# Hybrid block: RWKV recurrence plus sparse attention, projected and normalised

A Trainium2 kernel in Tile, and a series of changes to it. Each change is traced through the code, then its result is given.

The kernel walks the list `FM` of projection pieces; each piece is accumulated on the tensor engine from high and low float32r parts of weights and input, lands in one of two `ppool` PSUM banks or in one of six `banks`, and is evacuated by `evacuate`. Between projections, `progress` advances Python generators in named lanes: the RWKV blocks, the chain `solve`, the attention heads and the gates. `Pool` hands out PSUM banks and SBUF units of `arena_` while the code is traced, and dependency tracking on `banks_` and `arena_` orders each new user after the old one. Larger tiles share tags of `rp` with one slot each, so a later tile such as the zb store takes the slot of `waS` once every reader of `waS` has run. Weights rotate through the tags wr, wh and wl, and `pace` and `behind` add scheduling edges.

## The inputs

The reference program's inputs, by name, type and shape:

~~~text
x: float32 [1, 256, 2048]
pre_norm_g: float32 [1, 2048]
w_in: float32 [1, 2048, 7832]
rel_bias_table: float32 [32, 8]
cmp_pos_k: float32 [1, 32, 128]
cmp_pos_v: float32 [1, 32, 128]
cmp_k_w1: float32 [1, 4096, 128]
cmp_k_w2: float32 [1, 128, 128]
cmp_v_w1: float32 [1, 4096, 128]
cmp_v_w2: float32 [1, 128, 128]
rwkv_mu: float32 [1, 3200]
rwkv_w0: float32 [1, 1024]
rwkv_w2: float32 [1, 64, 1024]
rwkv_a0: float32 [1, 1024]
rwkv_a2: float32 [1, 64, 1024]
rwkv_k_k: float32 [1, 1024]
rwkv_k_a: float32 [1, 1024]
rwkv_r_k: float32 [1, 16, 64]
rwkv_ln_w: float32 [1, 1024]
rwkv_ln_b: float32 [1, 1024]
w_out: float32 [1, 2048, 2048]
post_norm_g: float32 [1, 2048]
~~~

## The kernel

This version passes the check below. Parts that the changes do not touch are left out, as marked.

~~~python
import math
from collections import deque
from contextlib import ExitStack, contextmanager
import numpy as np
import concourse.bass as bass
import concourse.tile as tile
from concourse import mybir
from concourse._compat import with_exitstack
F32 = mybir.dt.float32
F32R = mybir.dt.float32r
AF = mybir.ActivationFunctionType
ALU = mybir.AluOpType
P = 128
T = 256
D = 2048
NK = D // P
EPS = 1e-6
GN_EPS = 64e-5
DECAY = 0.5 * math.exp(-0.5)
SCALE = 128 ** -0.5
NEG = -1.0e30
C_Q, C_KC, C_VC, C_KS, C_VS, C_KW, C_VW, C_G, C_ZA = 0, 1024, 1280, 1536, 1792, 2048, 2304, 2560, 2584
C_R, C_K, C_V, C_WA, C_ZB = 3608, 4632, 5656, 6680, 6808
def _rwkv(h):
    return [(n, i) for m in (4 * h, 4 * h + 2) for n, i in (("k", m), ("k", m + 1), ("r", m), ("v", m), ("r", m + 1),
                                                            ("v", m + 1))]
_KV = [(n, i) for n in ("kc", "vc", "ks", "kw") for i in range(2)]
FM = [("wa", 0)] + _rwkv(0) + _KV
N_PRE_TM = len(FM) + 16
FM += _rwkv(1) + [("q", i) for i in range(8)]
FM += [("z" + n, i) for n in "ab" for i in range(8)]
BASE = {"wa": C_WA, "k": C_K, "r": C_R, "v": C_V, "kc": C_KC, "vc": C_VC, "ks": C_KS, "kw": C_KW,
        "q": C_Q, "zb": C_ZB, "za": C_ZA}
TMK = [0, 3, 6, 9, 12, 14, 16]
V_MU, V_G, V_W0, V_A0, V_KK, V_KA, V_RK, V_LNW, V_LNB = 0, 25, 41, 49, 57, 65, 73, 81, 89
NV = 97
K_ID, K_BO, K_CM, K_GM, K_Q, K_SM = 0, 128, 256, 384, 512, 544
NCONST = 800
N_SWITCH = 20
N_FIRST = 4
N_EARLY = 7
NA = 3
UNITS = 66
NSMALL = 2912
REST = 40.0
NLAST = 4
NHR = 4
NWARM = 11
NPP = 2
ZLAT = 1.0
GLAT = 1.5
CWLAT = 2.5
NL = 2
class Pool:
    def __init__(self, view, n, clock):
        self.view, self.clock = view, clock
        self.since = [0.0] * n
        self.busy = [False] * n
    def find(self, k, step=1):
        best = None
        for a in range(0, len(self.busy) - k + 1, step):
            if not any(self.busy[a:a + k]):
                beside = (a > 0 and self.busy[a - 1]) + (a + k < len(self.busy) and self.busy[a + k])
                late = max(0.0, max(self.since[a:a + k]) + REST - self.clock[0])
                key = (late, -beside if k < 3 else 0, a if k >= 3 else -a)
                if best is None or key < best[0]:
                    best = (key, a)
        return None if best is None else best[1]
    def take(self, k, step=1):
        a = self.find(k, step)
        self.busy[a:a + k] = [True] * k
        return Slot(self, a, k)
class Slot:
    def __init__(self, pool, a, k):
        self.pool, self.a, self.k = pool, a, k
        self.ap = pool.view(a, k)
    def __getitem__(self, i):
        return self.ap[i]
    def free(self, after=2.0):
        p = self.pool
        for j in range(self.a, self.a + self.k):
            p.busy[j] = False
            p.since[j] = p.clock[0] + after
class Kept:
    def __init__(self, ap):
        self.ap = ap
    def __getitem__(self, i):
        return self.ap[i]
    def free(self, after=0.0):
        pass
@with_exitstack
def hybrid_block(ctx: ExitStack, tc: tile.TileContext, xT, xtok, wfm, wtm, wout, vecs, gpost, lora, table,
                 onehot, consts, pos, cw1, cw2, out):
    nc = tc.nc
    PE, DVE, ACT, POOL, SP = nc.tensor, nc.vector, nc.scalar, nc.gpsimd, nc.sync
    cp = ctx.enter_context(tc.tile_pool(name="cp", bufs=1))
    wp = ctx.enter_context(tc.tile_pool(name="wp", bufs=4))
    rp = ctx.enter_context(tc.tile_pool(name="rp", bufs=1))
    tp = ctx.enter_context(tc.tile_pool(name="tp", bufs=2))
    dp = ctx.enter_context(tc.tile_pool(name="dp", bufs=2, space=bass.MemoryType.DRAM))
    ps = ctx.enter_context(tc.tile_pool(name="ps", bufs=1, space=bass.MemoryType.PSUM))
    level = {"fetch": 0, "chain": 1000000, "evac": 2000000, "rwkv": 3000000, "mix": 4000000, "proj": 5000000}
    @contextmanager
    def at(name):
        old, tc.cur_priority = tc.cur_priority, level[name]
        try:
            yield
        finally:
            level[name], tc.cur_priority = tc.cur_priority, old
    tc.cur_priority = level["mix"]
    now = [0.0]
    def mm(o, lhsT, rhs, **kw):
        n = 1
        for d_ in rhs.shape[1:]:
            n *= d_
        now[0] += n * (1 if rhs.dtype == F32R else 4) / 2400.0
        last[0] = PE.matmul(o, lhsT, rhs, **kw)
        if fresh[0]:
            fresh[0] = False
            behind(last[0], lastproj[0])
    last = [None]
    fresh, lastproj = [False], [None]
    def pace(ins, to=None):
        tc.add_manual_dep(ins.ins, (to or last[0]).ins.name,
                          mybir.DependencyInfo(mybir.DependencyClass.Sync, mybir.DependencyReason.DATA),
                          reason="pace")
    def behind(ins, prev):
        if prev is not None:
            tc.add_manual_dep(ins.ins, prev.ins.name,
                              mybir.DependencyInfo(mybir.DependencyClass.NoSync, mybir.DependencyReason.SCHED_ONLY),
                              reason="order")
        return ins
    def mms(calls, name="chain"):
        prev = None
        with at(name):
            for o, lhsT, rhs, kw in calls:
                mm(o, lhsT, rhs, **kw)
                prev = behind(last[0], prev)
    def transpose(o, i, idn):
        now[0] += 0.11
        ins = PE.transpose(out=o, in_=i, identity=idn)
        if fresh[0]:
            fresh[0] = False
            behind(ins, lastproj[0])
    small_ = cp.tile([P, NSMALL], F32, name="small")
    used = [0]
    def small(n):
        used[0] += n
        assert used[0] <= NSMALL
        return small_[:, used[0] - n:used[0]]
    arena_ = cp.tile([P, UNITS * T], F32, name="arena")
    arena = Pool(lambda a, k: arena_[:, a * T:(a + k) * T], UNITS, now)
    banks_ = ps.tile([P, 8, 512], F32, name="banks")
    banks = Pool(lambda a, k: banks_[:, NPP + a, :] if k == 1 else banks_[:, NPP + a:NPP + a + k, :], 8 - NPP, now)
    ppool = Pool(lambda a, k: banks_[:, a, :], NPP, now)
    def sb(k=1):
        while arena.find(k) is None:
            yield lambda: arena.find(k) is not None
        return arena.take(k)
    def bank():
        while banks.find(1) is None:
            yield lambda: banks.find(1) is not None
        return banks.take(1)
    def bank21():
        while banks.find(2, 2) is None or banks.busy.count(False) < 3:
            yield lambda: banks.find(2, 2) is not None and banks.busy.count(False) >= 3
        return banks.take(2, 2), banks.take(1)
    def bank2():
        while banks.find(2, 2) is None:
            yield lambda: banks.find(2, 2) is not None
        return banks.take(2, 2)
    lanes = {n: deque() for n in ("stage", "chain", "rwkv", "blk0", "blk1", "nsa0", "nsa1", "gate")}
    rank = {"stage": "rwkv", "chain": "chain", "rwkv": "rwkv", "blk0": "rwkv", "blk1": "rwkv", "nsa0": "mix", "nsa1": "mix",
            "gate": "mix"}
    running = {n: [0.0, None, 0.0] for n in lanes}
    def step(n):
        q, st = lanes[n], running[n]
        fresh[0] = n in ("chain","blk0","blk1","rwkv")
        try:
            with at(rank[n]):
                y = next(q[0])
            if callable(y):
                st[1] = y
            else:
                st[0], st[1] = now[0] + y, None
        except StopIteration:
            q.popleft()
            st[1] = None
    def can(n):
        return lanes[n] and (running[n][1] is None or running[n][1]())
    def progress():
        go = True
        lastproj[0] = last[0]
        while go:
            go = False
            for n in lanes:
                if can(n) and running[n][0] <= now[0]:
                    step(n)
                    go = True
                    break
        fresh[0] = False
    def wait():
        due = [running[n][0] for n in lanes if can(n)]
        assert due
        now[0] = max(now[0], min(due))
        progress()
    def until(cond):
        while not cond():
            wait()
    def pick(pool, k, step_=1):
        until(lambda: pool.find(k, step_) is not None)
        return pool.take(k, step_)
    def vcol(base, m):
        return vec[:, base + m:base + m + 1]
    xs_ = [cp.tile([P, NK // 2, 2, T], F32R, tag=f"X{q + 1}", name=f"xs{q}") for q in range(2)]
    xHL = [xs_[k // 8][:, k % 8].rearrange("p a t -> p (a t)") for k in range(NK)]
    xH, xL = [v[:, 0:T] for v in xHL], [v[:, T:2 * T] for v in xHL]
    xr = rp.tile([P, NK, T], F32, tag="GR", name="xr")
    vec = small(NV)
    epsT = small(2)
    rn = small(16)
    warm = small(2)
    idle = pick(arena, 1)
    with at("fetch"):
        ACT.dma_start(vec, vecs)
# ... lines 226 to 234 left out
    def load_raw(src, shape, name):
        raw = wp.tile(shape, F32, tag="wr", name="r" + name, bufs=4)
        SP.dma_start(raw, src)
        return raw, shape, name
    def cast(raw, shape, name):
        L = spare.pop(name, None)
        if L is None:
            L = wp.tile(shape, F32R, tag="wl", name="l" + name, bufs=3)
        H = wp.tile(shape, F32R, tag="wh", name="h" + name, bufs=4)
        ACT.activation(H, raw, AF.Copy)
        DVE.tensor_tensor(L, raw, H.bitcast(F32), op=ALU.subtract)
        return H, L
    def weights(j, hf):
        return wfm[j, :, 8 * hf:8 * hf + 8, :], [P, 8, P], f"f{j}{hf}_"
# ... lines 249 to 263 left out
    def fetch():
        if queue:
            with at("fetch"):
                ready.append(cast(*load_raw(*queue.pop(0))))
    def take():
        while queue and len(ready) < 4:
            fetch()
        return ready.pop(0)
    with at("fetch"):
        loads = [queue.pop(0) for j in range(N_FIRST)]
        raws = [wp.tile(sh, F32, tag="wr", name="r" + n, bufs=4) for _, sh, n in loads]
        def fetch_x(k0, k1):
            SP.dma_start(xr[:, k0:k1, :], xT[:, k0:k1, :])
        def fetch_w(j, q):
            SP.dma_start(raws[j][:, 4 * q:4 * q + 4, :], loads[j][0][:, 4 * q:4 * q + 4, :])
# ... lines 279 to 295 left out
        Hs = [wp.tile([P, 8, P], F32R, tag="wh", name="h" + n, bufs=4) for _, _, n in loads]
        Ls = [wp.tile([P, 8, P], F32R, tag="wl", name="l" + n, bufs=3) if j < 3 else
              rp.tile([P, 8, P], F32R, tag="KT", name="l" + n) for j, (_, _, n) in enumerate(loads)]
        def cast_w(j, q):
            s = slice(4 * q, 4 * q + 4)
            ACT.activation(Hs[j][:, s, :], raws[j][:, s, :], AF.Copy)
            DVE.tensor_tensor(Ls[j][:, s, :], raws[j][:, s, :], Hs[j][:, s, :].bitcast(F32), op=ALU.subtract)
        def cast_x(ks):
            for k in ks:
                g = vec[:, V_G + k:V_G + k + 1]
                if k % 4 < 3 or k < 4:
                    ACT.activation(xH[k], xr[:, k, :], AF.Copy, scale=g)
                else:
                    POOL.tensor_scalar(xH[k], xr[:, k, :], g, None, op0=ALU.mult)
                DVE.scalar_tensor_tensor(xL[k], xr[:, k, :], g, xH[k].bitcast(F32), op0=ALU.mult,
                                         op1=ALU.subtract)
# ... lines 312 to 319 left out
    def second():
        for raw, _, shape, name in later:
            with at("fetch"):
                ready.append(cast(raw.ap.rearrange("p (k t) -> p k t", k=8), shape, name))
            raw.free(1.0)
    def half_piece(pt, hf, beside=False):
        H, L = take()
# ... lines 327 to 364 left out
    def proj(j):
        beside = j >= N_SWITCH
        if j in (N_SWITCH - 2, N_SWITCH):
            if beside:
                renewed(1)
            for i in range(2):
                first.append(pick(banks if beside else ppool, 1))
                half_piece(first[i], 0, beside)
            if not beside:
                renewed(0)
        pt = first.popleft() if first else None
        if pt is None:
            pt = early.popleft() if early else pick(ppool, 1)
            half_piece(pt, 0, beside)
        half_piece(pt, 1, beside)
        marks.append(last[0])
        return pt
    ident = cst[:, K_ID:K_ID + P]
    bones = cst[:, K_BO:K_BO + P]
    cmat = cst[:, K_CM:K_CM + P]
    bonr = cp.tile([P, P], F32R, name="bonr")
    ACT.activation(bonr, bones, AF.Copy)
    idr = cp.tile([P, P], F32R, name="idr")
    ACT.activation(idr, ident, AF.Copy)
    gmask = cst[:, K_GM:K_GM + P]
    qsum = cst[:, K_Q:K_Q + 32]
    smask = cst[:, K_SM:K_SM + T]
    rst = small(2)
    rbc = small(T)
    ones = small(P)
    POOL.memset(ones, 1.0)
    def row_statistics():
        with at("fetch"):
            xts = pick(arena, 16)
            xt = xts.ap.rearrange("p (i c) -> p i c", i=2)
            part = small(8).rearrange("p (i c) -> p i c", i=2)
            for i in range(2):
                for q in range(2):
                    pace(SP.dma_start(xt[:, i, 1024 * q:1024 * q + 1024],
                                      xtok[i * P:(i + 1) * P, 1024 * q:1024 * q + 1024]), marks[0])
            for i in range(2):
                for q in range(4):
                    xq = xt[:, i, 512 * q:512 * q + 512]
                    ACT.activation(xq, xq, AF.Square, accum_out=part[:, i, q:q + 1])
            xts.free(1.0)
            DVE.tensor_reduce(out=rst, in_=part, axis=mybir.AxisListType.X, op=ALU.add)
            ACT.activation(rst, rst, AF.Sqrt, bias=epsT[:, 0:1], scale=1.0 / D)
            DVE.reciprocal(rst, rst)
            dg = pick(arena, 1)
            for i in range(2):
                DVE.tensor_scalar(dg[:, i * P:i * P + P], ident, rst[:, i:i + 1], None, op0=ALU.mult)
            rps = pick(banks, 1)
            mm(rps[:, 0:T], ones, dg[:], start=True, stop=True)
            DVE.tensor_copy(rbc, rps[:, 0:T])
            dg.free(1.0)
            rps.free(1.0)
    staged = []
    def stage():
        for q in range(2):
            xs = yield from sb(8)
            xv = xs.ap.rearrange("p (k t) -> p k t", k=8)
            pace(SP.dma_start(xv, xT[:, 8 * q:8 * q + 8, :]))
            yield 4.0
            for k in range(8):
                DVE.scalar_tensor_tensor(xv[:, k, :], xv[:, k, :], vcol(V_G, 8 * q + k), rbc, op0=ALU.mult,
                                         op1=ALU.mult)
                yield 1.0
            staged.append((xs, xv))
    def renewed(q):
        until(lambda: len(staged) > q)
        xs, xv = staged[q]
        with at("fetch"):
            for k in (0, 4):
                ACT.activation(xs_[q][:, k:k + 4, 0, :], xv[:, k:k + 4, :], AF.Copy)
                DVE.tensor_tensor(xs_[q][:, k:k + 4, 1, :], xv[:, k:k + 4, :],
                                  xs_[q][:, k:k + 4, 0, :].bitcast(F32), op=ALU.subtract)
        xs.free(3.0)
    omu, w0h, ka1, ka2 = small(25), small(16), small(8), small(8)
    DVE.tensor_scalar(omu, vec[:, V_MU:V_MU + 25], -1.0, 1.0, op0=ALU.mult, op1=ALU.add)
    DVE.tensor_scalar(w0h, vec[:, V_W0:V_W0 + 16], 0.5, None, op0=ALU.mult)
    DVE.tensor_scalar(ka2, vec[:, V_KA:V_KA + 8], 0.5, None, op0=ALU.mult)
    DVE.tensor_scalar(ka1, vec[:, V_KA:V_KA + 8], -0.5, 1.0, op0=ALU.mult, op1=ALU.add)
    lorS = rp.tile([P, 2, 1024], F32R, tag="lorS", name="lorS")
    waS = rp.tile([P, 4, T], F32R, tag="waS", name="waS")
    def lora_split():
        raw = yield from sb(4)
        pace(SP.dma_start(raw[:], lora), marks[-1])
        yield 3.0
        for a in range(2):
            s, o = slice(64 * a, 64 * a + 64), slice(64 - 64 * a, 128 - 64 * a)
            ACT.activation(lorS[s, a, :], raw[s], AF.Copy)
            DVE.tensor_tensor(lorS[o, a, :], raw[s], lorS[s, a, :].bitcast(F32), op=ALU.subtract)
        raw.free(4.0)
        yield 1.0
    def wa_split(wa):
        ACT.activation(wa[0:64, :], wa[0:64, :], AF.Tanh)
        for a in range(2):
            s = slice(64 * a, 64 * a + 64)
            for o in (slice(0, 64), slice(64, 128)):
                ACT.activation(waS[o, a, :], wa[s], AF.Copy)
            for o in (slice(0, 64), slice(64, 128)):
                DVE.tensor_tensor(waS[o, 2 + a, :], wa[s], waS[s, a, :].bitcast(F32), op=ALU.subtract)
        wa.free(3.0)
        yield 3.0
    mix, asked = [None, None], [False, False]
    def mix_tile(q):
        if asked[q]:
            yield lambda: mix[q] is not None
        else:
            asked[q] = True
            mix[q] = (yield from sb(8)).ap.rearrange("p (m t) -> p m t", m=8)
    bscr = dp.tile([8, P * 384], F32, name="bscr", bufs=1)
    def bias_rows():
# ... lines 478 to 494 left out
        yield 0.5
    def evacuate(o, pt, j, scale=1.0):
        t = tms[turn[0] % 2]
        turn[0] += 1
        if j < N_SWITCH:
            DVE.scalar_tensor_tensor(o, pt[:, :T], scale, rbc, op0=ALU.mult, op1=ALU.mult)
        else:
            ACT.activation(t, pt[:, T:2 * T], AF.Copy, scale=scale)
            DVE.scalar_tensor_tensor(o, pt[:, :T], scale, t, op0=ALU.mult, op1=ALU.add)
        pt.free(1.0)
# ... lines 505 to 509 left out
    def shifted(pt, j, c, o):
        with at("evac"):
            f, tm = fbuf[turn[0] % 2], tms[turn[0] % 2]
            evacuate(f[:, 1:T + 1], pt, j)
            ACT.activation(tm, f[:, 0:T], AF.Copy, scale=vcol(V_MU, c))
            DVE.scalar_tensor_tensor(o, f[:, 1:T + 1], omu[:, c:c + 1], tm, op0=ALU.mult, op1=ALU.add)
# ... lines 516 to 526 left out
    def open_half(hb):
        A = halves[hb]
        A.AR = rp.tile([P, 4, 4, 2, 64], F32, tag="AR", name=f"AR{hb}")
        A.GR = rp.tile([P, 4, 2, 4, P], F32, tag="GR", name=f"GR{hb}")
        A.VS = rp.tile([P, 4, 4, P], F32, tag="VS", name=f"VS{hb}")
        A.KT = rp.tile([P, 4, 4, P], F32, tag="KT", name=f"KT{hb}")
        A.PC = rp.tile([P, 4, 4], F32, tag="PC", name=f"PC{hb}", bufs=2)
        A.opened = True
        for par in range(2):
            POOL.memset(A.VS[64 * (1 - par):64 * (1 - par) + 64, :, par:4:2, :], 0.0)
    serial = iter(range(1000))
    def head_sums(o, s):
        h = tp.tile([P, T], F32R, tag="hr", name=f"hr{next(serial)}", bufs=NHR)
        l = tp.tile([P, T], F32R, tag="hr", name=f"hr{next(serial)}", bufs=NHR)
        ACT.activation(h, s[:], AF.Copy)
        DVE.tensor_tensor(l, s[:], h.bitcast(F32), op=ALU.subtract)
        mm(o[:, :T], bonr, h, start=True, stop=False)
        mm(o[:, :T], bonr, l, start=False, stop=True)
        s.free(1.0)
        yield 0.0
    def k_norm(A, i, m):
        sq = yield from sb()
        ACT.activation(sq[:], A.ks[i], AF.Square, scale=vcol(V_KK, m))
        sp = yield from bank()
        yield from head_sums(sp, sq)
        DVE.reciprocal(A.nrm[i], sp[:, :T])
        sp.free(3.0)
        yield 0.5
    def k_ready(A, i):
        for j in range(2):
            yield 0.3
            A.normed[i + j] = True
    def begin(hb):
        yield lambda: hb == 0 or halves[0].looped
        open_half(hb)
        yield 0.0
    def block(A, hb, i, m):
        yield lambda: A.opened and A.normed[i]
        yield from rwkv_k(A, i, m)
        yield from rwkv_r(A, i, m)
        yield from rwkv_v(A, i, m)
        A.blocks += 1
        if A.blocks == 4:
            lanes["chain"].append(solve(hb))
    def rwkv_k(A, i, m):
        st = A.m[i] = Half()
        k = A.ks[i]
        zw = yield from bank2()
        for a in range(2):
            lo = lorS[:, a, m * P:(m + 1) * P]
            mm(zw[:, a, 0:T], lo, waS[:, a, :], start=True, stop=False)
            mm(zw[:, a, 0:T], lo, waS[:, 2 + a, :], start=False, stop=True)
        u = yield from sb()
        ta = yield from sb()
        fk = yield from sb()
        ACT.activation(u[:], zw[:, 0, 0:T], AF.Tanh, bias=w0h[:, m:m + 1], scale=0.5)
        POOL.tensor_scalar(u[:], u[:], 1.0, None, op0=ALU.add)
        ACT.activation(ta[:], zw[:, 1, 0:T], AF.Tanh, bias=w0h[:, 8 + m:9 + m], scale=0.5)
        zw.free(2.0)
        POOL.tensor_scalar(fk[:], ta[:], ka2[:, m:m + 1], ka1[:, m:m + 1], op0=ALU.mult, op1=ALU.add)
        POOL.tensor_scalar(ta[:], ta[:], 0.5, 0.5, op0=ALU.mult, op1=ALU.add)
        DVE.tensor_tensor_scan(u[:], smask, u[:], 0.0, op0=ALU.mult, op1=ALU.add)
        yield 2.5
        pr = yield from sb()
        pi = yield from sb()
        st.prs = pr
        pr4 = st.pr = pr.ap.rearrange("p (c t) -> p c t", c=4)
        csv = u.ap.rearrange("p (c t) -> p c t", c=4)
        ACT.activation(pr4, csv, AF.Exp, scale=-DECAY)
        ACT.activation(pi[:], u[:], AF.Exp, scale=DECAY)
        u.free(1.0)
        POOL.tensor_copy(A.PC[:, i, :], pr4[:, :, 63:64].rearrange("p c o -> p (c o)"))
        k4 = k.rearrange("p (c t) -> p c t", c=4)
        DVE.scalar_tensor_tensor(A.AR[:, i, :, 0, 1:64], k4[:, :, 1:64], vcol(V_KK, m), pr4[:, :, 0:63], op0=ALU.mult,
                                 op1=ALU.mult)
        POOL.tensor_scalar(A.AR[:, i, :, 0, 0:1], k4[:, :, 0:1], vcol(V_KK, m), None, op0=ALU.mult)
        DVE.scalar_tensor_tensor(ta[:], k, vcol(V_KK, m), ta[:], op0=ALU.mult, op1=ALU.mult)
        DVE.tensor_tensor(k, k, fk[:], op=ALU.mult)
        fk.free(1.0)
        yield 1.0
        st.KBs = yield from sb(2)
        KB = st.KB = st.KBs.ap.rearrange("p (a b t) -> p a b t", a=2, b=4)
        pi4 = pi.ap.rearrange("p (a b t) -> p a b t", a=2, b=2)
        DVE.tensor_tensor(KB[:, :, 0:4:3, :], k.rearrange("p (a b t) -> p a b t", a=2, b=2), pi4, op=ALU.mult)
        yield 0.8
        DVE.scalar_tensor_tensor(ta[:], A.nrm[i], 1e24, ta[:], op0=ALU.min, op1=ALU.mult)
        DVE.scalar_tensor_tensor(KB[:, :, 1:3, :], ta.ap.rearrange("p (a b t) -> p a b t", a=2, b=2), -1.0, pi4,
                                 op0=ALU.mult, op1=ALU.mult)
        for t_ in (ta, pi):
            t_.free(1.0)
        yield 0.8
        ktp = yield from bank()
        for c in range(4):
            transpose(ktp[:, c * P:(c + 1) * P],
                      KB[:, c // 2, 2 * (c % 2):2 * (c % 2) + 2, :].rearrange("p a t -> p (a t)"), ident)
        ACT.activation(A.KT[:, i].rearrange("p c t -> p (c t)"), ktp[:], AF.Copy)
        ktp.free(2.0)
        yield 0.3
    def rwkv_r(A, i, m):
# ... lines 626 to 629 left out
        r = rs.ap
        DVE.tensor_tensor(A.AR[:, i, :, 1, :], r.rearrange("p (c t) -> p c t", c=4), st.pr, op=ALU.mult)
        st.prs.free(1.0)
        DVE.scalar_tensor_tensor(r, r, vcol(V_RK, m), k, op0=ALU.mult, op1=ALU.mult)
        A.left[i // 2] -= 1
        if not A.left[i // 2]:
            A.pair[i // 2].free(1.0)
        yield 0.8
        gp = yield from bank2()
        later = int(banks.since[gp.a + 1] > banks.since[gp.a])
        calls = []
        for c in range(4):
# ... lines 642 to 671 left out
    def solve(hb):
        A = halves[hb]
        GR, AR, VS, KT, PC = A.GR, A.AR, A.VS, A.KT, A.PC
        us = dp.tile([64, 32, 32], F32, tag="us", name=f"us{hb}")
# ... lines 676 to 684 left out
        U = Us.ap.rearrange("p (s t) -> p s t", s=32)[0:64]
        Z = Zs.ap.rearrange("p (s t) -> p s t", s=32)[0:64]
# ... lines 687 to 700 left out
        zs = dp.tile([64, 32, 32], F32, tag="zs", name=f"zs{hb}")
        zt = dp.tile([64, 32, 32], F32, tag="zt", name=f"zt{hb}")
# ... lines 703 to 707 left out
        ZT = ZTs.ap.rearrange("p (h a s) -> p h a s", h=8, a=2)
# ... lines 709 to 713 left out
        ZB = ZBs.ap.rearrange("p (j t) -> p j t", j=16)
# ... lines 715 to 760 left out
        for c in range(4):
# ... lines 762 to 777 left out
            G = yield from sb()
# ... lines 779 to 794 left out
            if c < 3:
# ... lines 796 to 810 left out
                SB = yield from sb(2)
# ... lines 812 to 816 left out
                if c < 2:
                    SC = yield from sb()
# ... lines 819 to 864 left out
    N_ = Half()
    N_.heads = [False] * 8
    KCH = rp.tile([P, 2, 528], F32R, tag="KCH", name="KCH")
    KCL = rp.tile([P, 2, 528], F32R, tag="KCL", name="KCL")
    post = small(64).rearrange("p (a j) -> p a j", a=2)
    w2t = small(2 * P).rearrange("p (a j) -> p a j", a=2)
    vcS = rp.tile([P, 2, P], F32R, name="vcS")
# ... lines 872 to 875 left out
    def fetch_cw(upto, must):
        while cwn[0] < upto and arena.find(4) is not None and (must or arena.busy.count(False) >= 12):
            n = cwn[0]
            cws[n] = arena.take(4)
            cwn[0] += 1
            pace(SP.dma_start(cws[n][:], cw1[n // 4, :, 8 * (n % 4):8 * (n % 4) + 8, :].rearrange("p j d -> p (j d)")),
                 marks[-2])
    def compress(a, nm):
# ... lines 884 to 919 left out
        yh = tp.tile([P, 32], F32, tag="yh", name=f"yh{nm}")
        DVE.tensor_scalar(yh, yps[:, 0:32], 0.5, None, op0=ALU.mult)
        yps.free(1.0)
        yt = tp.tile([P, 32], F32, tag="yt", name=f"yt{nm}")
# ... lines 924 to 933 left out
        else:
# ... lines 935 to 938 left out
            ACT.activation(vcS[64:80], opv, AF.Copy)
            DVE.tensor_tensor(vcS[32:48], opv, vcS[0:16].bitcast(F32), op=ALU.subtract)
        ops.free(2.0)
        ready_kv[nm] = True
        yield 0.4
    def nsa_head(h, qts):
        g = h // 4
        bs = yield from sb()
        b = bs.ap
        src = bscr[h:h + 1, 127:127 + 383 * P].rearrange("a (p w) -> (a p) w", p=P)[:, 0:T]
        SP.dma_start(b, src)
        yield lambda: all(ready_kv.values())
        yield from mix_tile(0)
        lgs = yield from sb(3)
        lg = lgs.ap
        lc = tp.tile([P, 2, 16], F32, tag="lc", name=f"lc{h}", bufs=3)
        lcs = tp.tile([P, 2, 80], F32R, tag="lcs", name=f"lcs{h}", bufs=2)
        mx = tp.tile([P, 2, 3], F32, tag="mx", name=f"mx{h}", bufs=3)
        sm = tp.tile([P, 2, 3], F32, tag="sm", name=f"sm{h}", bufs=3)
        POOL.memset(lcs.bitcast(F32), 0.0)
        POOL.memset(lc, 0.0)
        parts = []
        l1, l0 = yield from bank21()
        qh = tp.tile([P, T], F32R, tag="hr", name=f"qh{h}", bufs=NHR)
        ql = tp.tile([P, T], F32R, tag="hr", name=f"ql{h}", bufs=NHR)
        ACT.activation(qh, qts[:], AF.Copy)
        DVE.tensor_tensor(ql, qts[:], qh.bitcast(F32), op=ALU.subtract)
        qts.free(1.0)
        def logits(o, qs, ks):
            mm(o, qh[:, qs], KCH[:, g, ks], start=True, stop=False)
            mm(o, ql[:, qs], KCH[:, g, ks], start=False, stop=False)
            mm(o, qh[:, qs], KCL[:, g, ks], start=False, stop=True)
        logits(l0[:, 0:272], slice(0, P), slice(0, 272))
        parts.append([(l0[:, 128:135], b[:, 159:256:16], lc[:, 0, 0:7]),
                      (l0[:, 0:128], b[:, 128:256], lg[:, 0:128]),
                      (l0[:, 144:272], b[:, 128:256], lg[:, 384:512])])
        logits(l1[:, 0, 0:272], slice(P, T), slice(0, 272))
        logits(l1[:, 1, 0:256], slice(P, T), slice(272, 528))
        l1a = l1.ap
        l1f = l1a.rearrange("p a w -> p (a w)")
        b2 = b.rearrange("p (a w) -> p a w", a=2)
        sl = bass.AP(tensor=l1f.tensor, offset=l1f.offset, ap=[l1f.ap[0], [640, 2], [1, 128]])
        wi = bass.AP(tensor=l1f.tensor, offset=l1f.offset + 144, ap=[l1f.ap[0], [368, 2], [1, 128]])
        parts.append([(l1a[:, 0, 128:143], b[:, 31:256:16], lc[:, 1, 0:15]),
                      (sl, b2, lg[:, 128:384].rearrange("p (a w) -> p a w", a=2)),
                      (wi, b2, lg[:, 512:768].rearrange("p (a w) -> p a w", a=2))])
        for i in range(2):
            for j, (src, bb, dst) in enumerate(parts[i]):
                DVE.tensor_tensor_reduce(out=dst, in0=src, in1=bb, scale=1.0, scalar=-3.0e38, op0=ALU.add,
                                         op1=ALU.max, accum_out=mx[:, i, j:j + 1])
            DVE.tensor_scalar(mx[:, i, :], mx[:, i, :], -1e28, -1.0, op0=ALU.max, op1=ALU.mult)
            for j, (src, bb, dst) in enumerate(parts[i]):
                ACT.activation(dst, dst, AF.Exp, bias=mx[:, i, j:j + 1], accum_out=sm[:, i, j:j + 1])
            yield 1.2
        bs.free(1.0)
        l0.free(1.0)
        l1.free(2.0)
        yield 1.0
        DVE.tensor_scalar(sm, sm, 1e-30, None, op0=ALU.max)
        DVE.reciprocal(sm, sm)
        DVE.tensor_tensor(sm, sm, gate[:, :, h:24:8], op=ALU.mult)
        lgv = bass.AP(tensor=lg.tensor, offset=lg.offset, ap=[lg.ap[0], [384, 2], [1, 128]])
        DVE.tensor_tensor(lgv, lgv, sm[:, 0, 1:3, None].to_broadcast([P, 2, P]), op=ALU.mult)
        for j in (1, 2):
            dst = parts[1][j][2]
            ACT.activation(dst, dst, AF.Copy, scale=sm[:, 1, j:j + 1])
        DVE.tensor_tensor(lc, lc, sm[:, :, 0:1].to_broadcast([P, 2, 16]), op=ALU.mult)
        DVE.tensor_copy(lcs[:, :, 0:64].rearrange("p i (r n) -> p i r n", r=2)[:, :, :, 0:16],
                        lc[:, :, None, :].to_broadcast([P, 2, 2, 16]))
        DVE.tensor_tensor(lcs[:, :, 64:80], lc, lcs[:, :, 0:16].bitcast(F32), op=ALU.subtract)
        yield 2.4
        ptp, ctp = yield from bank21()
        ptf = ptp.ap.rearrange("p a w -> p (a w)")
        for j in range(6):
            transpose(ptf[:, j * P:(j + 1) * P], lg[:, j * P:(j + 1) * P], ident)
        for i in range(2):
            mm(ctp[0:80, i * P:(i + 1) * P], lcs[:, i, :], idr, start=True, stop=True)
        pT = lg
        cTt = tp.tile([P, T], F32R, tag="hr", name=f"cTt{h}", bufs=NHR)
        ACT.activation(cTt[0:80], ctp[0:80, 0:T], AF.Copy)
        ACT.activation(pT[:, 0:512], ptf[:, 0:512], AF.Copy)
        ACT.activation(pT[:, 512:768], ptf[:, 512:768], AF.Copy)
        ptp.free(2.0)
        ctp.free(2.0)
        yield 2.0
        op = yield from bank()
        gs = slice(g * P, (g + 1) * P)
        VV = N_.VV
# ... lines 1027 to 1035 left out
        yield 0.5
    late = {}
    def silu(j, zs):
        zt = yield from sb()
        z = zs.ap
        ACT.activation(zt[:], z, AF.Tanh)
        DVE.scalar_tensor_tensor(z, zt[:], 1.0, z, op0=ALU.add, op1=ALU.mult)
        zt.free(1.0)
        yield 0.5
        if j < 8:
            yield lambda: N_.heads[j]
            DVE.tensor_tensor(mix[0][:, j, :], mix[0][:, j, :], z, op=ALU.mult)
            zs.free(1.0)
            yield 0.3
    def split(hl, j, m):
        ACT.activation(hl[j], m, AF.Copy)
        DVE.tensor_tensor(hl[8 + j], m, hl[j].bitcast(F32), op=ALU.subtract)
    def gate_b(j, zs):
        yield lambda: halves[1].looped and halves[j // 4].done
        if 1 not in late:
            mb = rp.tile([P, 16, T], F32R, tag="GR", name="mixB")
            late[1] = [mb[:, q, :] for q in range(16)]
        m = mix[1][:, j, :]
        DVE.scalar_tensor_tensor(m, m, vcol(V_LNB, j), zs[:], op0=ALU.add, op1=ALU.mult)
        zs.free(1.0)
        split(late[1], j, m)
        yield 0.6
    def token_major():
        N_.VVs = pick(arena, 4)
        VV = N_.VV = N_.VVs.ap.rearrange("p (w i t) -> p w i t", w=2, i=2)
        for w in range(2):
            pts = [pick(pool, 1) for pool in (ppool, banks)]
            for hf in range(len(TMK) - 1):
                H, L = take()
# ... lines 1070 to 1092 left out
    for j, (nm, i) in enumerate(FM):
        if j == N_PRE_TM:
            token_major()
        if j == N_SWITCH - 6:
            lanes["stage"].append(stage())
        until(lambda: arena.find(4) is not None)
        pt = proj(j)
        if j == 0:
            row_statistics()
        A = halves[i // 4] if nm in ("k", "r", "v") else None
        if nm == "wa":
            wa = pick(arena, 1)
            shifted(pt, j, 24, wa[:])
            rw.append(wa_split(wa))
        elif nm == "k":
            h2 = (i % 4) // 2
            if i % 2 == 0:
                A.pair[h2] = pick(arena, 4)
                pv = A.pair[h2].ap.rearrange("p (a b t) -> p a b t", a=2, b=2)
                for q in range(2):
                    A.ks[i % 4 + q], A.nrm[i % 4 + q] = pv[:, 0, q], pv[:, 1, q]
                A.left = getattr(A, "left", [2, 2])
            shifted(pt, j, i, A.ks[i % 4])
            rw.append(k_norm(A, i % 4, i))
            if i % 2 == 1:
                rw.append(k_ready(A, i % 4 - 1))
                if i % 4 == 1:
                    rw.append(begin(i // 4))
                for q in (i - 1, i):
                    lanes[f"blk{q % 2}"].append(block(A, i // 4, q % 4, q))
        elif nm in ("r", "v"):
            o = pick(arena, 1)
            shifted(pt, j, (8 if nm == "r" else 16) + i, o[:])
            (A.r if nm == "r" else A.v)[i % 4] = o
        elif nm in ("kc", "vc"):
            if i == 0:
                cT[nm] = pick(arena, 2)
            with at("evac"):
                evacuate(cT[nm][:, i * T:i * T + T], pt, j)
            if i == 1:
                lanes["nsa0"].append(compress(("kc", "vc").index(nm), nm))
        elif nm in ("ks", "kw"):
# ... lines 1135 to 1137 left out
            for o, w in ((slice(0, 128), slice(0, 128)), (slice(400, 528), slice(128, 256))) if nm == "ks" else (
                    (slice(144, 400), slice(0, 256)),):
                ACT.activation(KCH[:, i, o], kt[:, w], AF.Copy)
                DVE.tensor_tensor(KCL[:, i, o], kt[:, w], KCH[:, i, o].bitcast(F32), op=ALU.subtract)
        elif nm == "q":
            qt = pick(arena, 1)
# ... lines 1144 to 1146 left out
        else:
            if i == 0:
                zt_ = rp.tile([P, 8 if nm == "za" else 4, T], F32, tag="lorS" if nm == "za" else "waS", name="all" + nm)
# ... lines 1150 to 1159 left out
    ma = [rp.tile([P, 4, T], F32R, tag=tag, name="mixA" + tag) for tag in ("KCH", "KCL")]
    ml = rp.tile([P, 8, T], F32R, tag="lorS", name="mixAL")
# ... lines 1162 to 1166 left out
    y2 = cp.tile([P, 2, D], F32, tag="X2", name="y2")
    yss = small(8).rearrange("p (a n) -> p a n", a=2)
    def out_mms(pt, i, H, L, j, first, last):
        xs = slice(i * P, (i + 1) * P)
        hl = late[j // 4]
        for k in range(2):
            kk_ = 2 * (j % 4) + k
            mm(pt, hl[kk_][:, xs], H[:, k, :], start=first and k == 0, stop=False)
            mm(pt, hl[8 + kk_][:, xs], H[:, k, :], start=False, stop=False)
        for k in range(2):
            mm(pt, hl[2 * (j % 4) + k][:, xs], L[:, k, :], start=False, stop=last and k == 1)
    def out_part(n, js, pool, order=None):
        pts = [pick(pool, 1) for i in range(2)]
        for pair in order or [[j] for j in js]:
            hl = [take() for j in pair]
            for i in range(2):
                with at("proj"):
                    for j, (H, L) in zip(pair, hl):
                        out_mms(pts[i][:], i, H, L, j, j == js[0], j == js[-1])
            progress()
        return pts
# ... lines 1188 to 1194 left out
    gpt = rp.tile([P, D], F32, tag="KT", name="gpt")
    SP.dma_start(gpt, bass.AP(tensor=gpost.tensor, offset=gpost.offset, ap=[[0, P], [1, D]]))
    xres = []
    for i in range(2):
        xres.append(rp.tile([P, D], F32, tag=("AR", "VS")[i], name=f"xres{i}"))
        SP.dma_start(xres[i], xtok[i * P:(i + 1) * P, :])
    so = cp.tile([P, NLAST, 2, 512], F32R, tag="X1", name="spares")
    spare.update((f"o3{8 - NLAST + q}_", so[:, q]) for q in range(NLAST))
    def out_evac(pt, i, n):
        yc = y2[:, i, 512 * n:512 * n + 512]
        jk = pick(arena, 2)
        if n < NA:
            DVE.tensor_tensor(yc, pt[:], yc, op=ALU.add)
            src = yc
        else:
            src = pt[:]
        ACT.activation(jk[:], src, AF.Square, accum_out=yss[:, i, n:n + 1])
        jk.free()
        DVE.tensor_tensor(yc, src, gpt[:, 512 * n:512 * n + 512], op=ALU.mult)
        pt.free()
# ... lines 1215 to 1251 left out
def _bucket(n):
    n = np.maximum(n, 0)
    nf = np.maximum(n, 1).astype(np.float32)
    large = 16 + (np.log(nf / np.float32(16)) / np.float32(math.log(64.0)) * np.float32(16)).astype(np.int32)
    return np.where(n < 16, n, np.minimum(large, 31))
def _constants():
# ... lines 1258 to 1266 left out
    c[:, K_Q:K_Q + 32] = np.tile(np.eye(32), (4, 1))
# ... lines 1268 to 1273 left out
def _layout(inputs):
    a = {k: np.asarray(v) for k, v in inputs.items()}
    x = a["x"][0]
    d = {}
    d["xT"] = x.T.reshape(NK, P, T).transpose(1, 0, 2)
    d["xtok"] = x
    w = a["w_in"][0].reshape(NK, P, -1)
    d["wfm"] = np.stack([w[:, :, BASE[n] + i * P:BASE[n] + (i + 1) * P].transpose(1, 0, 2) for n, i in FM])
    tm = []
    for i, c in enumerate((C_VS, C_VW)):
        cols = np.concatenate([np.arange(c, c + 256), np.arange(C_G + 12 * i, C_G + 12 * i + 12)])
        tm.append(w[:, :, cols].transpose(1, 0, 2))
    d["wtm"] = np.stack(tm)
    wo = a["w_out"][0].reshape(NK, P, 4, 512)
    d["wout"] = wo.reshape(8, 2, P, 4, 512).transpose(3, 0, 2, 1, 4)
    mu = a["rwkv_mu"][0]
    order = np.concatenate([np.arange(1024, 2048), np.arange(0, 1024), np.arange(2048, 3200)])
    fm = lambda v: v.reshape(-1, P).T
    d["vecs"] = np.concatenate([fm(mu[order]), fm(a["pre_norm_g"][0])] + [
        fm(a[n][0].reshape(-1)) for n in ("rwkv_w0", "rwkv_a0", "rwkv_k_k", "rwkv_k_a", "rwkv_r_k", "rwkv_ln_w",
                                          "rwkv_ln_b")], axis=1)
    d["gpost"] = a["post_norm_g"]
    d["lora"] = np.concatenate([a["rwkv_w2"][0], a["rwkv_a2"][0]], axis=0)
    d["table"] = a["rel_bias_table"]
    d["consts"], d["onehot"] = _constants()
    d["pos"] = np.stack([a["cmp_pos_k"][0].T, a["cmp_pos_v"][0].T], axis=1)
    d["cw1"] = np.stack([a[n][0].reshape(32, P, P).transpose(1, 0, 2) for n in ("cmp_k_w1", "cmp_v_w1")])
    d["cw2"] = np.stack([a["cmp_k_w2"][0], a["cmp_v_w2"][0]], axis=1)
    return {k: np.ascontiguousarray(v) for k, v in d.items()}
_INS = ["xT", "xtok", "wfm", "wtm", "wout", "vecs", "gpost", "lora", "table", "onehot", "consts", "pos", "cw1", "cw2"]
def kernel(**inputs):
    import concourse.bacc as _bacc
    from concourse.bass_utils import run_bass_kernel_spmd as _run
    d = _layout(inputs)
    nc = _bacc.Bacc("TRN2", target_bir_lowering=False, num_devices=1, dynamic_dma_scratch_size=1024)
    arrays, args = {}, []
    for name in _INS:
        v = d[name]
        arrays[f"in_{name}_dram"] = v
        args.append(nc.dram_tensor(f"in_{name}_dram", v.shape, mybir.dt.from_np(v.dtype), kind="ExternalInput").ap())
    args.append(nc.dram_tensor("out_0_dram", (T, D), F32, kind="ExternalOutput").ap())
# ... lines 1315 to 1319 left out
~~~

## The check

Each version is built for the chip and then run in the instruction-level simulator with its race detector on. The run must end, and the outputs must be finite and agree with the reference within bounds. A version can fail by a data race (a PSUM bank conflict among them), a semaphore race, a deadlock, NaN or inf, wrong values, a read of memory that it has not written, or a refusal by the build. The simulator fills memory that was never written with NaN and refuses most reads of bytes that still belong to an earlier tile. Tile gives a tile its slot at its first write; tiles of one tag take their slots in the order in which the code first writes them, while other ready work may be reordered; a deadlock over slots is found when the kernel is built.

## Change 1, to the kernel above

~~~diff
--- before.py
+++ after.py
@@ -27,8 +27,9 @@
 _KV = [(n, i) for n in ("kc", "vc", "ks", "kw") for i in range(2)]
 FM = [("wa", 0)] + _rwkv(0) + _KV
 N_PRE_TM = len(FM) + 16
-FM += _rwkv(1) + [("q", i) for i in range(8)]
-FM += [("z" + n, i) for n in "ab" for i in range(8)]
+NZ = 2
+FM += _rwkv(1) + [("zb", i) for i in range(NZ)] + [("q", i) for i in range(8)]
+FM += [("za", i) for i in range(8)] + [("zb", i) for i in range(NZ, 8)]
 BASE = {"wa": C_WA, "k": C_K, "r": C_R, "v": C_V, "kc": C_KC, "vc": C_VC, "ks": C_KS, "kw": C_KW,
         "q": C_Q, "zb": C_ZB, "za": C_ZA}
 TMK = [0, 3, 6, 9, 12, 14, 16]
@@ -36,7 +37,7 @@
 NV = 97
 K_ID, K_BO, K_CM, K_GM, K_Q, K_SM = 0, 128, 256, 384, 512, 544
 NCONST = 800
-N_SWITCH = 20
+N_SWITCH = 35
 N_FIRST = 4
 N_EARLY = 7
 NA = 3
~~~

The change projects zb pieces 0 and 1 before the q pieces, leaves the other six after za, and moves N_SWITCH from 20 to 35. Two things are to be checked: whether zt_ names the intended tile at every za and zb write, and whether the zb tile tagged waS can take its slot without waiting on rwkv_k reads that themselves depend on later work.

In the printed lines `zt_` is assigned only under `if i == 0`. The order is zb 0 and 1 (j = 33, 34), q (35 to 42), za (43 to 50), zb 2 to 7 (51 to 56). za 0 rebinds the name to the eight-piece tile on "lorS", and zb 2 binds nothing, so a zb 2 stored through `zt_` meets za values that `silu` multiplies in only after `N_.heads[j]`. That is a fault of values; slots are settled at build, earlier.

Tag "waS" has one slot in `rp`. `waS` leaves it after `rwkv_k` has read it for m = 4 to 7, and those blocks wait for `begin(1)` and `halves[0].looped`. zb 0's evacuation stands ahead of them and waits for the slot. At j = 33 `proj` put zb 0 and 1 into both `ppool` banks, so `token_major` at j = 37 cannot reuse one; its weights fill four wh and three wl slots. `progress` sets `lastproj[0] = last[0]`, and a step of `blk0` or `blk1` starts `behind` it. The remaining `waS` reads stand behind matmuls that wait for zb 0, which closes the circle.

Verdict: it deadlocks.

Result: the version deadlocked.

~~~text
DeadlockException: Deadlock detected!
Tile lcs2_3930 (needed by I-3933, InstMemset from kernel.py::959) is waiting for a slot of tag 'lcs' of pool 'tp' (bufs=2); all of that tag's slots are held by lcs0_3683, lcs1_3712.
Tile lc3_4046 (needed by I-4051, InstMemset from kernel.py::960) is waiting for a slot of tag 'lc' of pool 'tp' (bufs=3); all of that tag's slots are held by lc0_3682, lc1_3711, lc2_3929.
Tile allzb_2961 (needed by I-2962, InstTensorScalarPtr from kernel.py::501) is waiting for a slot of tag 'waS' of pool 'rp' (bufs=1); all of that tag's slots are held by waS_294.
Tile ht04__3283 (needed by I-3284, InstActivation from kernel.py::245) is waiting for a slot of tag 'wh' of pool 'wp' (bufs=4); all of that tag's slots are held by ht00__3107, ht01__3142, ht02__3175, ht03__3213.
[cut]
~~~

## Change 2, to the kernel above

~~~diff
--- before.py
+++ after.py
@@ -190,7 +190,6 @@
         return lanes[n] and (running[n][1] is None or running[n][1]())
     def progress():
         go = True
-        lastproj[0] = last[0]
         while go:
             go = False
             for n in lanes:
@@ -198,7 +197,6 @@
                     step(n)
                     go = True
                     break
-        fresh[0] = False
     def wait():
         due = [running[n][0] for n in lanes if can(n)]
         assert due
~~~

The change deletes from progress the assignment that records the latest matmul in lastproj and the one that clears fresh. Two things are to be checked: whether lane matmuls and transposes stay correctly ordered on banks_ and arena_ when lastproj[0] remains None, and whether the scheduler can still give every rotating tile, such as those tagged hr, wh and wl, a slot.

`lastproj` starts as `[None]` and no printed line now sets it. `mm` and `transpose` still test `fresh[0]`, but `behind` adds an edge only under `if prev is not None`, so a flag left set does nothing. The lost edges were `DependencyClass.NoSync` with reason `SCHED_ONLY` and carried no semaphore. Reads and writes of `banks_` and `arena_` are ordered by dependency tracking, and accesses to one bank are serialised in code order. No `start=True` can therefore slip into another open group of its bank and quadrants, whose bits it would clear as the Trainium skill's page "PSUM — Partial Sum Buffer" states. The first place holds.

`now[0]` advances before the flag is tested, and `can` and `running` never read it. Lanes step as they did, so tiles of hr (4 slots), wh (4) and wl (3) are first written in the same sequence with the same readers. A slot comes free when earlier tiles' accessors have run; with fewer edges, everything that could run still can. No new circle of waits arises.

Verdict: it passes the check.

Result: the version passed the check.

## Change 3, to the kernel above

~~~diff
--- before.py
+++ after.py
@@ -27,8 +27,9 @@
 _KV = [(n, i) for n in ("kc", "vc", "ks", "kw") for i in range(2)]
 FM = [("wa", 0)] + _rwkv(0) + _KV
 N_PRE_TM = len(FM) + 16
-FM += _rwkv(1) + [("q", i) for i in range(8)]
-FM += [("z" + n, i) for n in "ab" for i in range(8)]
+NZ = 2
+FM += _rwkv(1) + [("zb", i) for i in range(NZ)] + [("q", i) for i in range(8)]
+FM += [("za", i) for i in range(8)] + [("zb", i) for i in range(NZ, 8)]
 BASE = {"wa": C_WA, "k": C_K, "r": C_R, "v": C_V, "kc": C_KC, "vc": C_VC, "ks": C_KS, "kw": C_KW,
         "q": C_Q, "zb": C_ZB, "za": C_ZA}
 TMK = [0, 3, 6, 9, 12, 14, 16]
@@ -36,13 +37,12 @@
 NV = 97
 K_ID, K_BO, K_CM, K_GM, K_Q, K_SM = 0, 128, 256, 384, 512, 544
 NCONST = 800
-N_SWITCH = 20
+N_SWITCH = 35
 N_FIRST = 4
 N_EARLY = 7
 NA = 3
-UNITS = 66
+UNITS = 51
 NSMALL = 2912
-REST = 40.0
 NLAST = 4
 NHR = 4
 NWARM = 11
@@ -61,7 +61,7 @@
         for a in range(0, len(self.busy) - k + 1, step):
             if not any(self.busy[a:a + k]):
                 beside = (a > 0 and self.busy[a - 1]) + (a + k < len(self.busy) and self.busy[a + k])
-                late = max(0.0, max(self.since[a:a + k]) + REST - self.clock[0])
+                late = max(0.0, max(self.since[a:a + k]) - self.clock[0])
                 key = (late, -beside if k < 3 else 0, a if k >= 3 else -a)
                 if best is None or key < best[0]:
                     best = (key, a)
~~~

The change projects two zb pieces before q, moves N_SWITCH to 35, cuts the arena from 66 to 51 units, and removes REST from the choice of slots. Two things are to be checked: whether 51 units satisfy every sb and pick request, including the staged input and mix tiles, and whether zt_ and the slot tagged waS are safe for each zb write in the new order.

`find` refuses only units whose `busy` is set, and REST entered nothing but the ranking key `late`. 51 units instead of 66 change how often a unit passes on and which tenant a taker follows. The slots of `rp` do not come from the arena, and the circle below needs none of its units.

zb 0 stands at j = 33 and opens its tile on tag "waS", one slot, owned by `waS`. `rwkv_k` for m = 4 to 7 still has to read `waS`, in blocks that wait for `begin(1)` and `halves[0].looped`. zb 0's evacuation, earlier in the code, waits for those reads. zb 0 and 1 occupy both `ppool` banks, so `token_major` at j = 37, which picks one of them, waits for that evacuation. A step of `blk0` or `blk1` places its first matmul `behind` `lastproj[0]`, which `progress` takes from `last[0]`; the remaining `waS` reads so stand behind the stalled projections. Evacuation, projection and reads wait in a ring. In the printed lines `zt_` names the za tile by zb 2, a possible fault of values that a build without slots never reaches.

Verdict: it deadlocks.

Result: the version deadlocked.

~~~text
DeadlockException: Deadlock detected!
Tile VS1_3263 (needed by I-3266, InstMemset from kernel.py::536) is waiting for a slot of tag 'VS' of pool 'rp' (bufs=1); all of that tag's slots are held by VS0_672.
Tile lcs2_3956 (needed by I-3959, InstMemset from kernel.py::958) is waiting for a slot of tag 'lcs' of pool 'tp' (bufs=2); all of that tag's slots are held by lcs0_3676, lcs1_3705.
Tile lc3_3982 (needed by I-3987, InstMemset from kernel.py::959) is waiting for a slot of tag 'lc' of pool 'tp' (bufs=3); all of that tag's slots are held by lc0_3675, lc1_3704, lc2_3955.
Tile AR1_3261 (needed by I-3335, InstTensorScalarPtr from kernel.py::602) is waiting for a slot of tag 'AR' of pool 'rp' (bufs=1); all of that tag's slots are held by AR0_670.
[cut]
~~~
